# A change to a kernel

A Trainium2 kernel in raw Bass. Each change is traced through the code before it is run; then its result is given, and at the end why.

## The inputs

From the reference program:

~~~python
D_MODEL = 1024
BATCH = 1
SEQ = 1024
DEPTH = 2
DEC_BATCH = 8
DEC_SEQ = 1
PAST_LEN = 4096
PAGE_SIZE = 128
HEAD_DIM = 64
ROT_DIM = HEAD_DIM // 4
ROPE_THETA = 500000.0
DILATED_GROUPS = ((128, 1), (512, 4), (2048, 16))
N_GROUPS_A = len(DILATED_GROUPS)
N_HEADS_A = D_MODEL // HEAD_DIM
N_HEADS_B = D_MODEL // HEAD_DIM
N_KV_HEADS_B = 2
GQA_B = N_HEADS_B // N_KV_HEADS_B
WINDOW_B = 128
BLOCK_B = 128
D_FF = 2816
CONV_W = 3
N_MIXERS = 2
N_LAYERS_A = (DEPTH + 1) // 2
N_LAYERS_B = DEPTH // 2
ALPHA = (2.0 * DEPTH) ** 0.25
BETA = (8.0 * DEPTH) ** -0.25
LN_EPS = 1e-5
NEG_INF = -1e30
SCALE = 1.0 / math.sqrt(HEAD_DIM)
kernel_name = "hybrid_dilated_swa_sink_convffn_step"
~~~

The reference program's inputs, by name, type and shape:

~~~text
x_prompt: float32 [1, 1024, 1024]
x_sample: float32 [8, 1, 1024]
cache_a1: float32 [1, 8, 2, 128, 16, 64]
cache_a2: float32 [1, 8, 2, 512, 16, 64]
cache_a3: float32 [1, 8, 2, 2048, 16, 64]
cache_b: float32 [1, 8, 2, 128, 2, 64]
state_ffn: float32 [2, 8, 2, 2816]
w_qkv_a: float32 [1, 1024, 9216]
w_o_a: float32 [1, 1024, 1024]
w_qkv_b: float32 [1, 1024, 1280]
b_qkv_b: float32 [1, 1280]
sinks_b: float32 [1, 16]
w_o_b: float32 [1, 1024, 1024]
b_o_b: float32 [1, 1024]
w_up: float32 [2, 1024, 5632]
conv_w: float32 [2, 3, 2816]
conv_b: float32 [2, 2816]
w_down: float32 [2, 2816, 1024]
ln_g: float32 [2, 2, 1024]
ln_b: float32 [2, 2, 1024]
~~~

## The kernel

This version passes the check below. Parts that the changes do not touch are left out, as marked.

~~~python
import math
from contextlib import ExitStack
import numpy as np
import concourse.bass as bass
from concourse import mybir
F32 = mybir.dt.float32
F32R = mybir.dt.float32r
ALU = mybir.AluOpType
ACT = mybir.ActivationFunctionType
AX_X = mybir.AxisListType.X
P = 128
D = 1024
SEQ = 1024
NS = 8
T = SEQ + NS
# ... lines 16 to 26 left out
DFF = 2816
ALPHA = (2.0 * 2) ** 0.25
LN_EPS = 1e-5
SCALE = 1.0 / math.sqrt(HD)
BIG = 1e30
KT = D // P
PAIRS = NH // 2
QT = SEQ // P
FT = DFF // P
CHUNKS = ((0, 352), (352, 352), (704, T - 704))
NCH = len(CHUNKS)
CW = 352
KEYS = 128
def f32(ap):
    return ap.bitcast(F32)
# ... lines 42 to 63 left out
    pe.matmul(out, w_hi, x_hi, start=first, stop=False)
    pe.matmul(out, w_hi, x_lo, start=False, stop=False)
    return pe.matmul(out, w_lo, x_hi, start=False, stop=last)
# ... lines 67 to 107 left out
def mixer_a(nc, x_hi, x_lo, raw_ring, rows, dram, s_roll, s_stored):
    ctx = ExitStack()
    sems = []
    with ctx:
# ... lines 112 to 115 left out
        def sem(name):
            return semaphore(nc, "a_" + name, sems)
# ... lines 118 to 378 left out
        def _(act):
# ... lines 380 to 398 left out
            def exponentials(u):
                i, s = divmod(u, SUPER)
                q, g = pair_group(i)
                for j in range(2):
                    w0 = first_key(u, j)
                    for h in range(2):
                        c = g * 16 + h * 8 + 2 * s + j
                        need(act, s_masked, 4 * u + 2 * j + h + 1)
                        act.activation(sp[:, u % 2, j, h, w0:], sp[:, u % 2, j, h, w0:], ACT.Exp,
                                       bias=st[:, q % 2, c:c + 1], scale=-1.0,
# ... lines 409 to 438 left out
            def evacuate(i1, c):
# ... lines 440 to 448 left out
                bank = gb[(9 * i1 + c) % 2]
# ... lines 450 to 459 left out
            def body(u, i, s):
# ... lines 461 to 485 left out
                if u == NU - 3:
                    for half in range(2):
                        act.wait_ge(s_dmin, half + 1)
                        act.activation(probs[:, half, :], probs[:, half, :], ACT.Exp, scale=-1.0,
                                       bias=nmx[:, half:half + 1], accum_out=den[:, half:half + 1]).then_inc(s_dexp, 1)
# ... lines 491 to 558 left out
        def _(dve):
# ... lines 560 to 588 left out
            def factors(q):
# ... lines 590 to 604 left out
                dve.tensor_tensor(f_lo[:, :, :], fw[:, :, :], f32(f_hi[:, :, :]), ALU.subtract).then_inc(s_f, 1)
            def replicate_stats(w):
# ... lines 607 to 616 left out
                dve.tensor_tensor(copies2[w], cols[:, 32:48].unsqueeze(2).broadcast_to((P, 16, 16)),
                                  only2.unsqueeze(1).broadcast_to((P, 16, 16)), ALU.mult).then_inc(s_rep, 1)
            def merge_tile(q, j):
# ... lines 620 to 624 left out
                dve.tensor_tensor(fbm[:, :, :], x_bank[:, 0:NG * P].rearrange("p (g t) -> p g t", g=NG),
                                  o[:, p % 2, :, j * P:(j + 1) * P], ALU.mult).then_inc(s_fbm, 1)
                need(dve, s_fbm, k + 1)
                dve.tensor_reduce(o[:, p % 2, 0, j * P:(j + 1) * P], fbm[:, :, :].rearrange("p g t -> p t g"),
                                  op=ALU.add, axis=AX_X).then_inc(s_fbr, 1)
            def mask_scores(u):
# ... lines 631 to 633 left out
                for j in range(2):
                    w0 = first_key(u, j)
                    for h in range(2):
# ... lines 637 to 639 left out
                        dve.tensor_tensor_reduce(out=sp[:, u % 2, j, h, w0:],
                                                 in0=s_bank[h][:, 2 * P * j + w0:2 * P * (j + 1)], in1=mk,
                                                 scale=1.0, scalar=3.0e38, op0=ALU.add, op1=ALU.min,
                                                 accum_out=st[:, q % 2, c:c + 1]).then_inc(s_masked, 1)
            def turn(i1, r):
# ... lines 645 to 650 left out
                dve.tensor_tensor(rot[:, 0:width], rot[:, 0:width], sin[:, off:off + width], ALU.mult).then_inc(s_t1, 1)
# ... lines 652 to 687 left out
            def add_keys(i):
# ... lines 689 to 695 left out
                else:
                    dve.tensor_tensor(cols, cols, key_cols, ALU.add).then_inc(s_kadd, 1)
# ... lines 698 to 705 left out
            def normalise(half):
# ... lines 707 to 709 left out
                dve.tensor_scalar(probs[:, half, :], probs[:, half, :], den[:, col], None, ALU.mult).then_inc(s_dnorm, 1)
# ... lines 711 to 752 left out
            dve.tensor_tensor(ot, pv_bank[:, 0:PAIRS * NS].rearrange("p (m s) -> p m s", m=PAIRS), ot2,
                              ALU.add).then_inc(s_dot, 1)
        @block.tensor
        def _(pe):
# ... lines 757 to 924 left out
            def spread_own():
                pe.wait_ge(s_dn, 1)
                pe.wait_ge(s_pt, 2 * NU)
                for half in range(2):
                    for g in range(NG):
                        dst = pt_bank[1][:, g * PAIRS * NS:(g + 1) * PAIRS * NS].rearrange("p (m s) -> p m s", s=NS)
                        last = pe.matmul(dst[:, :, 4 * half:4 * half + 4], sel_h, dn[:, half, g], start=True, stop=True)
                last.then_inc(s_dfin, 1)
            def gather_heads(half, part):
                pe.wait_ge(s_dom, half + 1)
                dst = pv_bank[:, 0:PAIRS * NS].rearrange("p (m s) -> p m s", s=NS)
# ... lines 936 to 957 left out
FFN_BLOCKS = UP_BLOCKS + KT * len(DOWN_PIECES)
N_BLOCKS = NCH * (KT + FFN_BLOCKS)
N_STAGES = 2 * NCH
# ... lines 961 to 964 left out
ROWS_AT = NCH * KT + UP_BLOCKS + 4
def trunk_slots(layer):
    slots = [("o", c, m, 0) for c in range(NCH) for m in range(KT)]
    for c in range(NCH):
        slots += [(kind, c, m, j) for m in range(FT) for j, kind in enumerate("gu")]
        slots += [("d", c, m, j) for m in range(KT) for j in range(len(DOWN_PIECES))]
    if layer == 0:
        slots += [("p", 0, i, 0) for i in range(len(AHEAD))]
    return slots
def stage_of(kind, c):
    return c if kind == "o" else NCH + c
def stage_end(stage):
    return KT * (stage + 1) if stage < NCH else NCH * KT + FFN_BLOCKS * (stage - NCH + 1)
NORM = [("mean", 0, 0), ("center", 0, 0), ("square", 0, 0)]
NORM += [x for k in (1, 2, 3) for x in (("center", k, k), ("square", k, k), ("add", k, k + 1))]
NORM += [("fold", 0, 5), ("var", 0, 6), ("dev", 0, 6), ("inverse", 0, 6)]
NORM += [x for k in range(4) for x in (("scale", k, 7 + k), ("high", k, 7 + k), ("affine", k, 8 + k), ("low", k, 9 + k))]
# ... lines 982 to 987 stand in the diff
        return end + 2 + (10 if stage == 2 else 0)
    if stage == 0:
        return end + 2 + at + (1 if what == "var" else 0)
    if what == "affine":
        at += 0.5
    return (26, 66)[stage - 1] + int(2 * at) if stage < NCH else end + 2 + int(2 * at)
def norm_steps(b):
    for stage in range(N_STAGES - 1):
        for what, k, at in NORM:
            if norm_block(stage, what, at) == b:
                yield stage, what, k
def mixer_b_constants(rows):
    views, at = {}, 0
    for name, size in (("cos", T), ("sin", T), ("mask", 2 * P), ("ident", P), ("nsink", NH), ("bias", 2 + PAIRS)):
# ... lines 1002 to 1004 left out
def trunk(nc, x_hi, x_lo, banks, ring, rows, o_first, s_stored, dram, layer):
    ctx = ExitStack()
    sems = []
    final = layer == 1
# ... lines 1009 to 1013 left out
    with ctx:
        def sb(name, shape, dt=F32):
            return ctx.enter_context(nc.sbuf_tensor(f"t{layer}_" + name, shape, dt))
        def sem(name):
            return semaphore(nc, f"t{layer}_" + name, sems)
        g_bank, u_bank, z_bank, mean_bank, var_bank = banks[0:2], banks[2:4], banks[4:6], banks[6], banks[7]
# ... lines 1020 to 1025 left out
        rstd, mean_w = rows[:, a:a + CW], rows[:, a + CW:a + CW + P]
        sq2 = sb("sq2", [P, 2, CW])
        sq = sb("sq", [P, 2, CW])
        sums = sb("sums", [P, CW])
        sums2 = sb("sums2", [P, 2, CW])
        gbuf = sb("gbuf", [P, 2, CW + 2])
        acc = sb("acc", [P, 3, CW])
        hist = sb("hist", [P, FT, 2])
        gtail = sb("gtail", [P, FT, 2 + NS])
        state = sb("state", [P, FT, 2, NS])
        taps = sb("taps", [P, FT, 4])
        ln = sb("ln", [P, 2, 2, KT])
        bias = sb("bias", [P, KT])
        eps = sb("eps", [P, 1])
        s_const, s_bias, s_ohi, s_olo, s_set, s_next = (sem(x) for x in ("const", "bias", "ohi", "olo", "set", "next"))
        o_in = [sem(f"o_in{i}") for i in range(4)]
        w_in = [sem(f"w_in{i}") for i in range(RING)]
        s_whi, s_blk = sem("whi"), sem("blk")
        s_wlo = [sem("wlo_pool"), sem("wlo_dve")]
        s_first = sem("wlo_first")
        s_ze, s_zx, s_z, s_add, s_rows = (sem(x) for x in ("ze", "zx", "z", "add", "rows"))
        s_gev, s_hist, s_save, s_cv, s_conv, s_silu, s_mul, s_hhi, s_hlo = (
# ... lines 1048 to 1053 stand in the diff
            return parts[0][:, m, 0:n] if m < KT else parts[1][:, m - KT, 0:n]
        def prepared(parity):
            return len(range(parity, max(ready, 1), 2))
        def lowered(b):
            return b // 2 + 1 - prepared(b % 2)
        def arrived(b):
            return b // RING + 1 - (1 if b % RING < loaded else 0)
        def z_index(kind, c, m):
            return KT * stage_of(kind, c) + m
        def out_bank(kind, c, m):
            return banks[z_index(kind, c, m) % 6] if kind == "o" else z_bank[m % 2]
        def before_in_bank(kind, c, m):
            return z_index(kind, c, m) - (6 if kind == "o" else 2)
        def block_of(kind, c, m, j):
            if kind == "o":
                return KT * c + m
            base = NCH * KT + FFN_BLOCKS * c
# ... lines 1071 to 1092 left out
        def squared(stage, k, n):
            buf = (acc, sq2)[k - 2] if stage == N_STAGES - 1 and k > 1 else sq
            return buf[:, 0:2, 0:n]
        def two(ap, k, n):
            return ap[:, 2 * k:2 * k + 2, 0:n]
# ... lines 1098 to 1100 left out
        def _(sp):
# ... lines 1102 to 1126 left out
            if biased:
                sp.dma_start(bias[:, :], dram["bias_o"]).then_inc(s_bias, 16)
            for b in range(1, n_blocks):
# ... lines 1130 to 1132 left out
                if b == 3:
                    for dst, name in ((state[:, :, :, :], "state"), (taps[:, :, :], "taps"), (ln[:, :, :, :], "ln")):
                        sp.dma_start(dst, dram[name][layer]).then_inc(s_const, 16)
# ... lines 1136 to 1138 left out
                if stored(stage_of("d", c - 1)) and kind == "g" and m == 14:
# ... lines 1140 to 1142 left out
                    sp.dma_start(dram["yT"].rearrange("(m p) t -> p m t", p=P)[:, :, off:off + n],
                                 z[(NCH + store_y) % 2][:, :, 0:n]).then_inc(s_out, 16)
            if not final:
                views = mixer_b_constants(rows)
                sp.wait_ge(s_blk, N_BLOCKS)
# ... lines 1148 to 1152 left out
            if final:
                off, n = CHUNKS[NCH - 1]
                for k in range(KT // 2):
                    need(sp, s_y, KT * (N_STAGES - 1) + k + 1)
                    need(sp, s_yodd, k + 1)
                    sp.dma_start(two(dram["yT"].rearrange("(m p) t -> p m t", p=P)[:, :, off:off + n], k, n),
                                 two(z[(N_STAGES - 1) % 2], k, n)).then_inc(s_out, 16)
# ... lines 1160 to 1163 left out
        def _(act):
            def split(b):
# ... lines 1166 to 1168 left out
                act.copy(w_hi[:, b % RING, cols], raw[:, b % RING, cols]).then_inc(s_whi, 1)
            def split_o(c, q):
                src, hi, _ = o_part(c, q)
                need(act, o_in[q], 16 * c)
                act.copy(hi, src).then_inc(s_ohi, 1)
            def add_bias(b, c, m):
                n = CHUNKS[c][1]
                need(act, s_blk, b)
                act.activation(out_bank("o", c, m)[:, 0:n], out_bank("o", c, m)[:, 0:n], ACT.Identity,
                               bias=bias[:, m:m + 1]).then_inc(s_ze, 1)
# ... lines 1179 to 1182 left out
            def high_h(c, m):
                n = CHUNKS[c][1]
                act.wait_ge(s_mul, unit(c, m) + 1)
                act.copy(hidden(h_hi, m, n), acc[:, unit(c, m) % 3, 0:n]).then_inc(s_hhi, 1)
            def gate_rows(b, c, m):
                n = CHUNKS[c][1]
                act.wait_ge(s_blk, b)
                need(act, s_conv, unit(c, m) - 1)
                need(act, s_save, unit(c, m) - 1)
                act.copy(gbuf[:, m % 2, 2:2 + n], g_bank[m % 2][:, 0:n]).then_inc(s_gev, 1)
            def squares(stage, k):
                n, zz = CHUNKS[stage % NCH][1], z[stage % 2]
                act.wait_ge(s_zc, 4 * stage + k + 1)
                if k == 0:
                    need(act, s_red, 4 * stage)
                    need(act, s_var, stage)
                    act.activation(sums2[:, :, 0:n], two(zz, k, n), ACT.Square).then_inc(s_sq, 1)
                else:
# ... lines 1201 to 1207 stand in the diff
                need(act, s_norm, 4 * stage)
                act.activation(rstd[:, 0:n], var_bank[:, 0:n], ACT.Sqrt, bias=eps[:, 0:1]).then_inc(s_sd, 1)
            def high_x(stage, k):
                (off, n), part = CHUNKS[stage % NCH], stage // NCH
                act.wait_ge(s_norm, 4 * stage + k + 1)
                for m in (2 * k, 2 * k + 1):
                    if stored(stage) and stage == N_STAGES - 1 and m % 2:
                        continue
                    if stored(stage):
                        act.activation(z[stage % 2][:, m, 0:n], z[stage % 2][:, m, 0:n], ACT.Identity,
                                       scale=ln[:, part, 0, m:m + 1], bias=ln[:, part, 1, m:m + 1]).then_inc(s_y, 1)
                    else:
                        act.activation(x_hi[:, m, off:off + n], z[stage % 2][:, m, 0:n], ACT.Identity,
                                       scale=ln[:, part, 0, m:m + 1], bias=ln[:, part, 1, m:m + 1]).then_inc(s_xhi, 1)
            def norm(stage, what, k):
                if what == "square":
                    squares(stage, k)
                if what == "dev":
                    deviation(stage)
                if what == "high":
                    high_x(stage, k)
# ... lines 1229 to 1235 left out
            for b in range(n_blocks):
# ... lines 1237 to 1241 left out
                if kind == "o" and m == 6 and c + 1 < NCH:
                    for q in range(4):
                        split_o(c + 1, q)
                if kind == "g" and m > 1:
                    high_h(c, m - 2)
                if kind == "u":
                    gate_rows(b, c, m)
                    if m > 0:
                        silu(c, m - 1)
                if kind == "d" and m == 0 and j == 0:
                    silu(c, FT - 1)
                    high_h(c, FT - 2)
                if kind == "d" and m == 0 and j == 1:
                    high_h(c, FT - 1)
                if b == 8:
# ... lines 1257 to 1263 stand in the diff
            pool.memset(hist[:, :, :], 0.0).then_inc(s_set, 1)
            pool.memset(mean_w, 1.0 / D).then_inc(s_set, 1)
            pool.memset(eps[:, :], LN_EPS).then_inc(s_set, 1)
            def split(b):
                cols = slice(0, pieces(b) * P)
                pool.wait_ge(s_whi, b + 1 - ready)
                pool.tensor_tensor(w_lo[:, b % RING, cols], raw[:, b % RING, cols],
                                   f32(w_hi[:, b % RING, cols]), ALU.subtract).then_inc(s_wlo[0], 1)
            def add_z(kind, c, m):
                if m == 0:
                    return
                stage = stage_of(kind, c)
                zi, n, zp = z_index(kind, c, m), CHUNKS[c][1], stage % 2
                pool.wait_ge(s_z, zi + 1)
                if m == 1:
                    need(pool, s_mean, stage)
                else:
                    pool.wait_ge(s_add, 7 * stage + m - 1)
                first = z[zp][:, 0, 0:n] if m == 1 else sums[:, 0:n]
                pool.tensor_tensor(sums[:, 0:n], first, z[zp][:, m, 0:n], ALU.add).then_inc(s_add, 1)
            def low_h(c, m):
                n = CHUNKS[c][1]
                pool.wait_ge(s_hhi, unit(c, m) + 1)
                pool.tensor_tensor(hidden(h_lo, m, n), acc[:, unit(c, m) % 3, 0:n], f32(hidden(h_hi, m, n)),
                                   ALU.subtract).then_inc(s_hlo, 1)
            def norm(stage, what, k):
                n, zp, part = CHUNKS[stage % NCH][1], stage % 2, stage // NCH
                if what == "affine" and stored(stage) and stage == N_STAGES - 1:
                    m = 2 * k + 1
                    pool.wait_ge(s_norm, 4 * stage + k + 1)
                    pool.tensor_scalar(z[zp][:, m, 0:n], z[zp][:, m, 0:n], ln[:, part, 0, m:m + 1],
                                       ln[:, part, 1, m:m + 1], ALU.mult, ALU.add).then_inc(s_yodd, 1)
                if what == "affine" and not stored(stage):
                    for m in (2 * k, 2 * k + 1):
                        pool.wait_ge(s_xhi, KT * stage + m + 1)
                        pool.tensor_scalar(z[zp][:, m, 0:n], z[zp][:, m, 0:n], ln[:, part, 0, m:m + 1],
                                           ln[:, part, 1, m:m + 1], ALU.mult, ALU.add).then_inc(s_y, 1)
            for b in range(n_blocks):
# ... lines 1302 to 1312 left out
                if kind == "g":
                    if c == 0 and m == 0:
                        pool.wait_ge(s_set, 1)
                    if c > 0:
                        pool.wait_ge(s_save, unit(c - 1, m) + 1)
                    need(pool, s_conv, unit(c, m) - 1)
                    pool.tensor_copy(gbuf[:, m % 2, 0:2], hist[:, m, :]).then_inc(s_hist, 1)
                if kind == "u":
                    n = CHUNKS[c][1]
                    pool.wait_ge(s_gev, unit(c, m) + 1)
                    pool.wait_ge(s_hist, unit(c, m) + 1)
                    if c < NCH - 1:
                        pool.tensor_copy(hist[:, m, :], gbuf[:, m % 2, n:n + 2]).then_inc(s_save, 1)
                    else:
                        pool.tensor_copy(gtail[:, m, :], gbuf[:, m % 2, n - NS:n + 2]).then_inc(s_save, 1)
                if kind == "d" and m == 0 and j == 1:
                    low_h(c, FT - 1)
                if b == 8:
                    pool.wait_ge(s_const, 48)
# ... lines 1332 to 1339 stand in the diff
            def split(b):
                cols = slice(0, pieces(b) * P)
                dve.wait_ge(s_whi, b + 1 - ready)
                dve.tensor_tensor(w_lo[:, b % RING, cols], raw[:, b % RING, cols],
                                  f32(w_hi[:, b % RING, cols]), ALU.subtract).then_inc(s_wlo[1] if b % 2 else s_first, 1)
            def split_o(c, q):
                src, hi, lo = o_part(c, q)
                dve.wait_ge(s_ohi, 4 * (c - staged) + q + 1)
                dve.tensor_tensor(lo, src, f32(hi), ALU.subtract).then_inc(s_olo, 1)
            def residual(kind, c, m):
                zi, (off, n) = z_index(kind, c, m), CHUNKS[c]
                stage = stage_of(kind, c)
                dst = z[stage % 2][:, m, 0:n]
                if m % 2 == 0 and stage >= 2:
                    if stored(stage - 2):
                        dve.wait_ge(s_out, 16 * (stage - 2 - NCH + 1))
                    else:
                        dve.wait_ge(s_ln, 4 * (stage - 2) + m // 2 + 1)
                bank = out_bank(kind, c, m)[:, 0:n]
                if biased and kind == "o":
                    dve.wait_ge(s_ze, zi + 1)
                else:
                    dve.wait_ge(s_blk, block_of(kind, c, m, 2) + 1)
                dve.scalar_tensor_tensor(out=bank, in0=f32(x_hi[:, m, off:off + n]), scalar=ALPHA,
                                         in1=bank, op0=ALU.mult, op1=ALU.add).then_inc(s_zx, 1)
                dve.wait_ge(s_zx, zi + 1)
                dve.scalar_tensor_tensor(out=dst, in0=f32(x_lo[:, m, off:off + n]), scalar=ALPHA,
                                         in1=bank, op0=ALU.mult, op1=ALU.add).then_inc(s_z, 1)
# ... lines 1368 to 1372 left out
            def convolve(c, m):
# ... lines 1374 to 1380 left out
                if c == NCH - 1:
                    ins = dve.scalar_tensor_tensor(out=acc[:, unit(c, m) % 3, k:n], in0=gbuf[:, mp, 2 + k:2 + n], scalar=tap(m, 2),
                                                   in1=state[:, m, 0, :], op0=ALU.mult, op1=ALU.add)
                chain(c, m, 0, ins)
                ins = dve.scalar_tensor_tensor(out=a, in0=gbuf[:, mp, 1:1 + k], scalar=tap(m, 1), in1=a,
                                               op0=ALU.mult, op1=ALU.add)
                chain(c, m, 1, ins)
                dve.scalar_tensor_tensor(out=a, in0=gbuf[:, mp, 2:2 + k], scalar=tap(m, 2), in1=a,
                                         op0=ALU.mult, op1=ALU.add).then_inc(s_conv, 1)
            def gate(b, c, m):
                n, a = CHUNKS[c][1], acc[:, unit(c, m) % 3, :]
                dve.wait_ge(s_blk, b)
                dve.wait_ge(s_silu, unit(c, m) + 1)
                dve.tensor_tensor(a[:, 0:n], a[:, 0:n], u_bank[m % 2][:, 0:n], ALU.mult).then_inc(s_mul, 1)
            def center(stage, k):
                n = CHUNKS[stage % NCH][1]
                zz = two(z[stage % 2], k, n)
                dve.wait_ge(s_mean, stage + 1)
                dve.tensor_tensor(zz, zz, mean_bank[:, 0:n].unsqueeze(1).broadcast_to((P, 2, n)),
                                  ALU.subtract).then_inc(s_zc, 1)
            def add_squares(stage, k):
# ... lines 1402 to 1408 stand in the diff
                dve.tensor_tensor(sums2[:, 0, 0:n], sums2[:, 0, 0:n], sums2[:, 1, 0:n], ALU.add).then_inc(s_red, 1)
            def inverse(stage):
                n = CHUNKS[stage % NCH][1]
                dve.wait_ge(s_sd, stage + 1)
                dve.reciprocal(rstd[:, 0:n], rstd[:, 0:n]).then_inc(s_rstd, 1)
            def scale(stage, k):
# ... lines 1415 to 1420 stand in the diff
                off, n = CHUNKS[stage % NCH]
                dve.wait_ge(s_y, KT * stage + 2 * k + 2)
                dve.tensor_tensor(two(x_lo[:, :, off:off + n], k, n), two(z[stage % 2], k, n),
                                  f32(two(x_hi[:, :, off:off + n], k, n)), ALU.subtract).then_inc(s_ln, 1)
            def norm(stage, what, k):
                if what == "center":
                    center(stage, k)
                if what == "add":
                    add_squares(stage, k)
                if what == "fold":
                    fold_squares(stage)
                if what == "inverse":
                    inverse(stage)
                if what == "scale":
                    scale(stage, k)
                if what == "low" and not stored(stage):
                    low_x(stage, k)
            def sample_rows():
                taps_of = lambda i: taps[:, :, i].unsqueeze(2).broadcast_to((P, FT, NS))
                old, new = state[:, :, 0, :], state[:, :, 1, :]
                dve.tensor_tensor(old, old, taps_of(0), ALU.mult).then_inc(s_rows, 1)
                dve.wait_ge(s_rows, 1)
                dve.tensor_tensor(old, old, taps_of(3), ALU.add)
                dve.tensor_tensor(new, new, taps_of(1), ALU.mult).then_inc(s_rows, 1)
                dve.wait_ge(s_rows, 2)
                dve.tensor_tensor(old, old, new, ALU.add).then_inc(s_rows, 1)
# ... lines 1447 to 1452 left out
            for b in range(n_blocks):
# ... lines 1454 to 1456 left out
                if kind == "o" and m == 6 and c + 1 < NCH:
                    for q in range(4):
                        split_o(c + 1, q)
                if kind == "u":
                    convolve(c, m)
                    if m > 0:
                        gate(b - 1, c, m - 1)
                if kind == "d" and m == 0 and j == 0:
                    gate(b, c, FT - 1)
                if b == 8:
                    dve.wait_ge(s_const, 48)
                if b == ROWS_AT:
                    sample_rows()
                for stage, what, k in norm_steps(b):
# ... lines 1471 to 1479 stand in the diff
            def keep_busy(n):
                for _ in range(n):
                    pe.matmul(var_bank[:, 0:CW], x_hi[:, 0, 0:P], x_hi[:, 1, 0:CW], start=True, stop=True)
            if not staged:
                keep_busy(12)
            def operands(b):
                kind, c, m, j = slots[b]
                off, n = CHUNKS[c]
                if kind == "o":
                    if m == 0 and c > 0:
                        pe.wait_ge(s_olo, 4 * (c - staged) + 4)
                    need(pe, s_z, before_in_bank(kind, c, m) + 1)
                    return out_bank(kind, c, m), h_hi[c % 2][:, 0:KT, 0:n], h_lo[c % 2][:, 0:KT, 0:n]
                if kind == "g":
# ... lines 1494 to 1496 left out
                    if c == 0 and m < 2:
                        pe.wait_ge(s_z, NCH * KT - 6 + m + 1)
                    return g_bank[m % 2], x_hi[:, :, off:off + n], x_lo[:, :, off:off + n]
                if kind == "u":
                    need(pe, s_mul, unit(c, m) - 1)
                    if c == 0 and m < 2:
                        pe.wait_ge(s_z, NCH * KT - 4 + m + 1)
                    return u_bank[m % 2], x_hi[:, :, off:off + n], x_lo[:, :, off:off + n]
                k0, nk = KT * j, DOWN_PIECES[j]
                if m == 0:
                    pe.wait_ge(s_hlo, FT * c + k0 + nk)
# ... lines 1508 to 1511 left out
            def multiply(b):
                kind, c, m, j = slots[b]
                n, nk, wp = CHUNKS[c][1], pieces(b), b % RING
                first, last_block = kind != "d" or j == 0, kind != "d" or j == 2
# ... lines 1516 to 1525 left out
                last.then_inc(s_blk, 1)
            def project_ahead(b):
                i, wp = slots[b][2], b % RING
                pe.wait_ge(s_wlo[b % 2], lowered(b))
                for c in range(2):
                    off, n = CHUNKS[c]
                    if i == 2:
                        pe.wait_ge(s_z, N_STAGES * KT - 1 + c)
                    for kt in range(KT):
                        cols = slice(kt * P, (kt + 1) * P)
                        last = product(pe, banks[2 * i + c][:, 0:n], w_hi[:, wp, cols], w_lo[:, wp, cols],
                                       x_hi[:, kt, off:off + n], x_lo[:, kt, off:off + n], kt == 0, kt == KT - 1)
                        if (i, c, kt) == MEAN_AT:
                            norm(N_STAGES - 1, "mean")
                        if (i, c, kt) == VAR_AT:
                            norm(N_STAGES - 1, "var")
                last.then_inc(s_blk, 1)
            def norm(stage, what):
                n = CHUNKS[stage % NCH][1]
                if what == "mean":
                    if stage == 0:
                        pe.wait_ge(s_set, 3)
                    pe.wait_ge(s_add, 7 * (stage + 1))
                    need(pe, s_zc, 4 * stage)
                    pe.matmul(mean_bank[:, 0:n], mean_w, sums[:, 0:n], start=True, stop=True).then_inc(s_mean, 1)
                if what == "var":
# ... lines 1552 to 1566 stand in the diff
    with ctx:
        def sb(name, shape, dt=F32):
            return ctx.enter_context(nc.sbuf_tensor("b_" + name, shape, dt))
        def sem(name):
            return semaphore(nc, "b_" + name, sems)
        raw, w_hi, w_lo = ring
        views = mixer_b_constants(rows)
        cos, sin, mask, ident, nsink, bias = (views[name] for name in ("cos", "sin", "mask", "ident", "nsink", "bias"))
        o = sb("o", [P, 2, SEQ - CW])
        ot = sb("d_ot", [P, PAIRS, NS])
        o_hi, o_lo = o_first
        k_hi = sb("k_hi", [P, SEQ], F32R)
# ... lines 1579 to 1623 left out
        (s_scores, s_masked, s_min, s_shift, s_probs, s_es, s_den, s_rden, s_normed, s_ptr, s_pt, s_pv,
         s_oev) = (sem(x) for x in ("scores", "masked", "min", "shift", "probs", "es", "den", "rden",
# ... lines 1626 to 1628 left out
        (s_dcon, s_dk, s_dvs, s_dz, s_dkey, s_dmin, s_dexp, s_des, s_dstep, s_dnorm, s_dtr, s_dpts, s_dn, s_dval, s_dom,
         s_dfin, s_dot) = (sem("d_" + x) for x in ("con", "k", "vs", "z", "key", "min", "exp", "es", "step", "norm", "tr", "pts",
# ... lines 1631 to 1682 left out
        def _(sp_e):
# ... lines 1684 to 1702 left out
            for dst, src in ((vb, dram["cache_b"][:, 1].rearrange("b k f -> k b f")), (diag, dram["diag1"]),
                             (sel_h, dram["sel_h"]), (own[:, :, :], dram["own"]), (own_x[:, :, :, :], dram["own_x"]),
                             (sink[:, :], dram["sink_rows"])):
                sp_e.dma_start(dst, src).then_inc(s_dcon, 16)
# ... lines 1707 to 1731 left out
        def _(act):
            def split(b):
                act.wait_ge(w_in[slot(b)], 16 * ((b - 3) // 2 + 1))
                act.wait_ge(s_gemm, b - 1 if b < 5 else 3 * (b - 3))
                act.copy(w_hi[:, slot(b)], raw[:, slot(b)]).then_inc(s_whi, 1)
            def prepare(b):
                act.wait_ge(w_in[1], 16 * (3 + RING - b))
                act.wait_ge(s_gemm, (LEAD + 3 * (PAIRS - 2), LEAD + 3 * (PAIRS - 3), 1)[b])
                act.copy(w_hi[:, b], raw[:, 1]).then_inc(s_whi, 1)
            def evacuate_v(ch):
# ... lines 1742 to 1745 left out
                act.activation(vt[:, off:off + width], src[:, 0:width], ACT.Identity, bias=bias[:, AHEAD[V]:AHEAD[V] + 1]).then_inc(s_vt, 1)
            def evacuate(r):
# ... lines 1748 to 1753 left out
                act.activation(ev[:, r % 2, 0:width], src[:, 0:width], ACT.Identity, bias=bias[:, b:b + 1],
                               scale=1.0 if is_key(r) else -SCALE).then_inc(s_evac, 1)
            def high(r):
# ... lines 1757 to 1766 left out
                act.copy(place(r, k_hi, q_hi), qp[:, r % 2, 0:n]).then_inc(s_rhi, 1)
            def turned_probs(s):
                for i in range(2):
# ... lines 1770 to 1772 left out
                    act.copy(pt[s % 2][:, i, c0:], pt_bank[i][:, c0:]).then_inc(s_pt, 1)
# ... lines 1774 to 1785 left out
            def exponentials(s):
                need(act, s_min, s + 1)
                for i in range(2):
                    w0 = first_key(s, i)
                    for h in range(2):
                        act.activation(sp[:, s % 3, i, h, w0:], sp[:, s % 3, i, h, w0:], ACT.Exp,
                                       bias=nm[:, s % 3, i, h:h + 1], scale=-1.0,
# ... lines 1793 to 1810 left out
            act.copy(v[:, 0:4].rearrange("p a b c -> p (a b c)"), v_bank[0][:, :]).then_inc(s_vev, 1)
            for r in (7, 8):
                high(r)
            def body(s):
# ... lines 1815 to 1823 left out
                if s < NSTEP:
                    exponentials(s)
                    if s == 0:
                        act.wait_ge(s_vtr, 2)
                        act.copy(v[:, 4:8].rearrange("p a b c -> p (a b c)"), v_bank[1][:, :]).then_inc(s_vev, 1)
# ... lines 1829 to 1832 left out
                if s == NSTEP - 2:
                    act.wait_ge(s_dmin, 1)
                    for half in range(2):
                        act.activation(probs[:, half, 1:], gemm_bank[:, half * kc + 1:(half + 1) * kc], ACT.Exp, scale=-1.0,
                                       bias=nmx[:, half:half + 1], accum_out=dden[:, half:half + 1]).then_inc(s_dexp, 1)
                    act.activation(des, dts, ACT.Exp).then_inc(s_des, 1)
                if s == NSTEP:
                    act.wait_ge(s_dtr, 1)
                    act.copy(pts, gemm_bank[:, 0:2 * P].rearrange("p (h c) -> p h c", h=2)).then_inc(s_dpts, 1)
            steps(body)
        @block.gpsimd
        def _(pool):
            def split(b):
                need(pool, s_whi, b - 2)
                need(pool, s_wlo, b - 3)
                pool.tensor_tensor(w_lo[:, slot(b)], raw[:, slot(b)], f32(w_hi[:, slot(b)]), ALU.subtract).then_inc(s_wlo, 1)
            def prepare(b):
                pool.wait_ge(s_whi, NBLK - 3 + RING - b)
                pool.tensor_tensor(w_lo[:, b], raw[:, 1], f32(w_hi[:, b]), ALU.subtract).then_inc(s_wlo, 1)
            def rotate(r):
                off, width, n = tokens(r)
                need(pool, s_evac, r + 1)
                pool.tensor_tensor(t2[:, 0:width], ev[:, r % 2, 0:width], cos[:, off:off + width],
                                   ALU.mult).then_inc(s_t2, 1)
# ... lines 1857 to 1860 left out
                pool.tensor_tensor(qp[:, r % 2, 0:width], rot[:, 0:width], t2[:, 0:width], ALU.add).then_inc(s_qp, 1)
            def cosine(r):
# ... lines 1863 to 1867 left out
                pool.tensor_tensor(qp[:, r % 2, 0:width], ev[:, r % 2, 0:width], cos[:, off:off + width],
                                   ALU.mult).then_inc(s_t2, 1)
            def low(r):
# ... lines 1871 to 1873 left out
                pool.tensor_tensor(place(r, k_lo, q_lo), qp[:, r % 2, 0:n], f32(place(r, k_hi, q_hi)),
                                   ALU.subtract).then_inc(s_rlo, 1)
# ... lines 1876 to 1894 left out
        def _(dve):
            swap = [i ^ (ROT // 2) if i < ROT else i for i in range(32)]
            def split(b):
                need(dve, s_whi, b - 2)
                dve.tensor_tensor(w_lo[:, slot(b)], raw[:, slot(b)], f32(w_hi[:, slot(b)]), ALU.subtract).then_inc(s_wlo, 1)
            def rotate(r):
# ... lines 1901 to 1905 left out
                dve.tensor_tensor(rot[:, 0:width], rot[:, 0:width], sin[:, off:off + width], ALU.mult).then_inc(s_t1, 1)
            def rotate_early(r):
# ... lines 1908 to 1911 left out
                dve.tensor_tensor(qp[:, r % 2, 0:width], rot[:, 0:width], qp[:, r % 2, 0:width], ALU.add).then_inc(s_qp, 1)
            def low_o(s):
# ... lines 1914 to 1918 left out
                dve.tensor_tensor(o_lo[:, n, a:b], weighed(s)[:, 0:b - a], f32(o_hi[:, n, a:b]), ALU.subtract).then_inc(s_low, 1)
            def mask_scores(s):
# ... lines 1921 to 1936 left out
                dve.tensor_tensor(ts[:, s % 3], nm[:, s % 3], sink, ALU.subtract).then_inc(s_shift, 1)
            def invert(s):
                need(dve, s_probs, 4 * s + 4)
                need(dve, s_es, s + 1)
                dve.tensor_tensor(den[:, s % 3], den[:, s % 3], es[:, s % 3], ALU.add).then_inc(s_den, 1)
# ... lines 1942 to 1944 left out
                for i in range(2):
                    w0 = first_key(s, i)
                    for h in range(2):
                        dve.tensor_scalar(sp[:, s % 3, i, h, w0:], sp[:, s % 3, i, h, w0:],
                                          rden[:, s % 3, i, h:h + 1], None, ALU.mult).then_inc(s_normed, 1)
            dve.tensor_scalar(nsink[:, :], nsink[:, :], -1.0, None, ALU.mult)
            dve.tensor_scalar(bias[:, 2:], bias[:, 2:], -SCALE, None, ALU.mult).then_inc(s_prep, 1)
# ... lines 1952 to 1962 left out
            def smallest():
# ... lines 1964 to 1969 left out
                dve.tensor_tensor(dts, nmx, sink[:, 0:1].broadcast_to((P, 2)), ALU.add).then_inc(s_dmin, 1)
# ... lines 1971 to 2023 left out
        def _(pe):
# ... lines 2025 to 2110 left out
            def value_products():
# ... lines 2112 to 2118 left out
                dst = gemm_bank[:, 0:PAIRS * NS].rearrange("p (m s) -> p m s", s=NS)
# ... lines 2120 to 2122 left out
            def gather_heads():
                pe.wait_ge(s_dom, 1)
                dst = gemm_bank[:, PAIRS * NS:2 * PAIRS * NS].rearrange("p (m s) -> p m s", s=NS)
# ... lines 2126 to 2156 left out
def roll_pieces(dram, it):
    pieces = []
    for g, rows in ((2, 8), (1, 1), (0, 1), (3, 1)):
        src, dst = (dram["cache_b"], dram["roll_b"]) if g == 3 else (dram[f"cache{g}"], dram[f"roll{g}"])
# ... lines 2161 to 2174 left out
def build(nc, dram):
    x_hi = nc.alloc_sbuf_tensor("x_hi", [P, KT, T], F32R)
    x_lo = nc.alloc_sbuf_tensor("x_lo", [P, KT, T], F32R)
    raw = nc.alloc_sbuf_tensor("raw", [P, RING, KT * P], F32)
    rows = nc.alloc_sbuf_tensor("rows", [P, 2 * NG * T], F32)
# ... lines 2180 to 2182 left out
    banks = [nc.alloc_psum_tensor(f"bank{i}", [P, 512], F32) for i in range(8)]
# ... lines 2184 to 2276 left out
def kernel(**inputs):
# ... lines 2278 to 2281 left out
    dram = {k: nc.dram_tensor(k, v.shape, F32, kind="ExternalInput").ap() for k, v in ins.items()}
    dram.update({k: nc.dram_tensor(k, s, F32, kind="ExternalOutput").ap() for k, s in OUTPUTS.items()})
    dram.update({k: nc.dram_tensor(k, s, F32, kind="Internal").ap() for k, s in SCRATCH.items()})
# ... lines 2285 to 2302 left out
~~~

## The check

Each version is built for the chip and then run in the instruction-level simulator with its race detector on. The run must end, and the outputs must be finite and agree with the reference within bounds. A version can fail by a data race, a semaphore race, a deadlock, NaN or inf, wrong values, a read of memory that it has not written, or a refusal by the build. The simulator fills memory that was never written with NaN and refuses most reads of bytes that still belong to an earlier tile.

## Change 1, to the kernel above

~~~diff
--- before.py
+++ after.py
@@ -982,6 +982,7 @@
 NORM.sort(key=lambda x: x[2])
 LAST = [("mean", 0)] + [(x, k) for x in ("center", "square") for k in range(4)] + [("add", k) for k in (1, 2, 3)]
 LAST += [("fold", 0), ("var", 0), ("dev", 0), ("inverse", 0)] + [(x, k) for x in ("scale", "high", "affine", "low") for k in range(4)]
+ENDED = [(x, k) for x in ("scale", "high", "affine") for k in range(4)]
 def norm_block(stage, what, at):
     end = stage_end(stage)
     if what == "mean":
@@ -1048,6 +1049,10 @@
             sem(x) for x in ("gev", "hist", "save", "cv", "conv", "silu", "mul", "hhi", "hlo"))
         s_mean, s_zc, s_sq, s_red, s_var, s_sd, s_rstd, s_norm, s_xhi, s_y, s_yodd, s_ln, s_out = (
             sem(x) for x in ("mean", "zc", "sq", "red", "var", "sd", "rstd", "norm", "xhi", "y", "yodd", "lnd", "out"))
+        end = N_STAGES - 1
+        s_tail, s_delta, s_dsq, s_dcopy, s_less, s_var_in = (
+            sem(x) for x in ("tail", "delta", "delta_sq", "delta_copy", "less", "var_in"))
+        last_block = N_BLOCKS - 1
         def unit(c, m):
             return FT * c + m
         def hidden(parts, m, n):
@@ -1201,7 +1206,23 @@
                     if stage == N_STAGES - 1 and k == 2:
                         act.wait_ge(s_hlo, NCH * FT)
                     need(act, s_red, 4 * stage + (0 if stage == N_STAGES - 1 else k - 1))
-                    act.activation(squared(stage, k, n), two(zz, k, n), ACT.Square).then_inc(s_sq, 1)
+                    if final and stage == end and k == 3:
+                        act.activation(squared(stage, k, n)[:, 0], zz[:, KT - 2, 0:n], ACT.Square).then_inc(s_sq, 1)
+                    else:
+                        act.activation(squared(stage, k, n), two(zz, k, n), ACT.Square).then_inc(s_sq, 1)
+            def load_root():
+                act.wait_ge(s_save, NCH * FT)
+                act.activation(gbuf[:, 0, 0:1], eps[:, 0:1], ACT.Sqrt)
+            def end_of_norm():
+                n = CHUNKS[NCH - 1][1]
+                act.wait_ge(s_z, KT * N_STAGES)
+                act.wait_ge(s_red, 4 * N_STAGES)
+                act.activation(sq[:, 0, 0:n], z[end % 2][:, KT - 1, 0:n], ACT.Square).then_inc(s_sq, 1)
+                act.wait_ge(s_delta, 1)
+                act.activation(sq[:, 1, 0:n], banks[0][:, 0:n], ACT.Square).then_inc(s_dsq, 1)
+                act.copy(sq2[:, 0, 0:n], banks[0][:, 0:n]).then_inc(s_dcopy, 1)
+                act.wait_ge(s_var_in, 1)
+                act.activation(rstd[:, 0:n], sums[:, 0:n], ACT.Sqrt, bias=eps[:, 0:1]).then_inc(s_sd, 1)
             def deviation(stage):
                 n = CHUNKS[stage % NCH][1]
                 act.wait_ge(s_var, stage + 1)
@@ -1257,7 +1278,14 @@
                     act.wait_ge(s_const, 48)
                 for stage, what, k in norm_steps(b):
                     norm(stage, what, k)
-            for what, k in LAST:
+                if final and b == last_block - 2:
+                    load_root()
+                if final and b == last_block - 1:
+                    for k in range(4):
+                        squares(end, k)
+            if final:
+                end_of_norm()
+            for what, k in ENDED if final else LAST:
                 norm(N_STAGES - 1, what, k)
         @block.gpsimd
         def _(pool):
@@ -1332,8 +1360,13 @@
                 for stage, what, k in norm_steps(b):
                     norm(stage, what, k)
             if final:
-                add_z("d", NCH - 1, KT - 1)
-            for what, k in LAST:
+                n = CHUNKS[NCH - 1][1]
+                pool.wait_ge(s_dcopy, 1)
+                for k in (2, 3):
+                    zz = two(z[end % 2], k, n)
+                    pool.tensor_tensor(zz, zz, sq2[:, 0, 0:n].unsqueeze(1).broadcast_to((P, 2, n)),
+                                       ALU.subtract).then_inc(s_less, 1)
+            for what, k in ENDED if final else LAST:
                 norm(N_STAGES - 1, what, k)
         @block.vector
         def _(dve):
@@ -1402,7 +1435,47 @@
                 n = CHUNKS[stage % NCH][1]
                 dve.wait_ge(s_sq, 4 * stage + k + 1)
                 need(dve, s_red, 4 * stage + k - 1)
+                if final and stage == end and k == 3:
+                    dve.tensor_tensor(sums2[:, 0, 0:n], sums2[:, 0, 0:n], squared(stage, k, n)[:, 0], ALU.add).then_inc(s_red, 1)
+                    return
                 dve.tensor_tensor(sums2[:, :, 0:n], sums2[:, :, 0:n], squared(stage, k, n), ALU.add).then_inc(s_red, 1)
+            def center_seven():
+                off, n = CHUNKS[NCH - 1]
+                zz, shift = z[end % 2], -KT / (KT - 1)
+                dst = zz[:, KT - 1, 0:n]
+                dve.tensor_scalar(dst, f32(x_hi[:, KT - 1, off:off + n]), ALPHA, None, ALU.mult).then_inc(s_tail, 1)
+                dve.wait_ge(s_tail, 1)
+                dve.scalar_tensor_tensor(out=dst, in0=f32(x_lo[:, KT - 1, off:off + n]), scalar=ALPHA, in1=dst,
+                                         op0=ALU.mult, op1=ALU.add).then_inc(s_tail, 1)
+                dve.wait_ge(s_mean, N_STAGES)
+                for k in range(3):
+                    dve.scalar_tensor_tensor(out=two(zz, k, n), in0=mean_bank[:, 0:n].unsqueeze(1).broadcast_to((P, 2, n)),
+                                             scalar=shift, in1=two(zz, k, n), op0=ALU.mult, op1=ALU.add).then_inc(s_zc, 1)
+                dve.scalar_tensor_tensor(out=zz[:, KT - 2, 0:n], in0=mean_bank[:, 0:n], scalar=shift, in1=zz[:, KT - 2, 0:n],
+                                         op0=ALU.mult, op1=ALU.add).then_inc(s_zc, 1)
+                dve.wait_ge(s_tail, 2)
+                dve.scalar_tensor_tensor(out=dst, in0=mean_bank[:, 0:n], scalar=shift, in1=dst,
+                                         op0=ALU.mult, op1=ALU.add).then_inc(s_tail, 1)
+                for k in (1, 2, 3):
+                    add_squares(end, k)
+                fold_squares(end)
+            def less_delta(k):
+                n = CHUNKS[NCH - 1][1]
+                zz = two(z[end % 2], k, n)
+                dve.tensor_tensor(zz, zz, banks[0][:, 0:n].unsqueeze(1).broadcast_to((P, 2, n)), ALU.subtract)
+            def end_of_norm():
+                n = CHUNKS[NCH - 1][1]
+                dst = z[end % 2][:, KT - 1, 0:n]
+                dve.wait_ge(s_blk, N_BLOCKS)
+                dve.wait_ge(s_tail, 3)
+                dve.tensor_tensor(dst, dst, out_bank("d", NCH - 1, KT - 1)[:, 0:n], ALU.add).then_inc(s_z, 1)
+                dve.wait_ge(s_delta, 1)
+                less_delta(0)
+                dve.wait_ge(s_var, N_STAGES)
+                dve.wait_ge(s_dsq, 1)
+                dve.tensor_tensor(sums[:, 0:n], var_bank[:, 0:n], sq[:, 1, 0:n], ALU.subtract).then_inc(s_var_in, 1)
+                less_delta(1)
+                inverse(end)
             def fold_squares(stage):
                 n = CHUNKS[stage % NCH][1]
                 dve.wait_ge(s_red, 4 * stage + 3)
@@ -1415,6 +1488,8 @@
                 n = CHUNKS[stage % NCH][1]
                 zz = two(z[stage % 2], k, n)
                 dve.wait_ge(s_rstd, stage + 1)
+                if final and stage == end and k > 1:
+                    dve.wait_ge(s_less, k - 1)
                 dve.tensor_tensor(zz, zz, rstd[:, 0:n].unsqueeze(1).broadcast_to((P, 2, n)),
                                   ALU.mult).then_inc(s_norm, 1)
             def low_x(stage, k):
@@ -1471,9 +1546,11 @@
                     norm(stage, what, k)
                 for tile in tile_due(b):
                     residual(*tile)
+                if final and b == last_block - 1:
+                    center_seven()
             if final:
-                residual("d", NCH - 1, KT - 1)
-            for what, k in LAST:
+                end_of_norm()
+            for what, k in ENDED if final else LAST:
                 norm(N_STAGES - 1, what, k)
         @block.tensor
         def _(pe):
@@ -1552,15 +1629,30 @@
                     pe.wait_ge(s_red, 4 * (stage + 1))
                     need(pe, s_sd, stage)
                     pe.matmul(var_bank[:, 0:n], mean_w, sums2[:, 0, 0:n], start=True, stop=True).then_inc(s_var, 1)
+            def mean_of_seven():
+                n = CHUNKS[NCH - 1][1]
+                pe.wait_ge(s_add, 7 * end + KT - 2)
+                pe.wait_ge(s_zc, 4 * end)
+                pe.matmul(mean_bank[:, 0:n], mean_w, sums[:, 0:n], start=True, stop=True).then_inc(s_mean, 1)
+            def end_of_norm():
+                n = CHUNKS[NCH - 1][1]
+                pe.wait_ge(s_red, 4 * N_STAGES)
+                pe.wait_ge(s_sd, end)
+                pe.matmul(var_bank[:, 0:n], mean_w, sums2[:, 0, 0:n], start=True, stop=False)
+                pe.wait_ge(s_z, KT * N_STAGES)
+                pe.matmul(banks[0][:, 0:n], mean_w, z[end % 2][:, KT - 1, 0:n], start=True, stop=True).then_inc(s_delta, 1)
+                pe.wait_ge(s_sq, 4 * N_STAGES + 1)
+                pe.matmul(var_bank[:, 0:n], mean_w, sq[:, 0, 0:n], start=False, stop=True).then_inc(s_var, 1)
             for b in range(N_BLOCKS):
                 for stage, what, k in norm_steps(b):
                     norm(stage, what)
+                if final and b == last_block - 1:
+                    mean_of_seven()
                 multiply(b)
             for b in range(N_BLOCKS, n_blocks):
                 project_ahead(b)
             if final:
-                for what, k in LAST:
-                    norm(N_STAGES - 1, what)
+                end_of_norm()
 def mixer_b(nc, x_hi, x_lo, banks, ring, rows, o_first, s_stored, dram):
     ctx = ExitStack()
     sems = []
~~~

### Trace

1. The hunks in order.
- `ENDED`: only scale, high and affine for the last stage.
- New semaphores `s_tail, s_delta, s_dsq, s_dcopy, s_less, s_var_in`; names `end` = 5 and `last_block` = 227.
- Scalar: `squares` k=3 covers tile 6 only; `load_root` writes `gbuf[:, 0, 0:1]`; `end_of_norm` uses `sq`, `sq2`, `banks[0]`, `sums`, `rstd`. The squares move to b=226.
- Pool: the last `add_z` goes; two subtractions on z tiles 4 to 7 come in.
- Vector: short add for k=3, `center_seven`, `less_delta`, `end_of_norm`; `scale` waits on `s_less`.
- Tensor: `mean_of_seven` before block 226; `end_of_norm` into `var_bank` and `banks[0]`.

2. Constants. KT=8, FT=22, NCH=3, N_STAGES=6. `N_BLOCKS = NCH * (KT + FFN_BLOCKS)` with 44 up blocks and 8 x 3 down pieces gives 228. Blocks 225, 226, 227 are tile 7 of chunk 2, j=0, 1, 2. Chunk 2 has off=704, n=328. z[end % 2] is z[1]; tile 7 goes to `z_bank[1]` = banks[5], mean is banks[6], var is banks[7]. banks[0] is `g_bank[0]`.

3. Algebra. `mean_bank` holds S7/1024. `shift` = -8/7 subtracts S7/896, the mean of seven tiles. `banks[0]` = sum(z7 - mu7)/1024, and the other seven tiles sum to zero after centering, so delta = mu - mu7. Variance = E[(z-mu7)^2] - delta^2, formed by `sums = var_bank - sq[:, 1]`. Tile 7 is ALPHA*x_hi + ALPHA*x_lo - mu7 + bank, equal to the old residual, centered. The values are right.

4. Mean on the tensor queue. `s_add >= 7*5+6` = 41: five full stages give 35, and m=1..6 of stage 5 give 6. The removed seventh addition has no remaining waiter in the final layer. `s_zc >= 20` is five stages of four, so `mean_bank` is free. `s_mean` becomes 6, as `dve.wait_ge(s_mean, N_STAGES)` asks.

5. Can block 226 deadlock? The chain is residual tile 6 (needs `s_blk >= 225`), pool `add_z`, mean, center, Scalar squares, Vector adds. Blocks 0 to 225 are issued before the mean, so `s_blk` reaches 226. `tile_due` is left out; the residual call comes before `center_seven` in the loop body, and only tile 7 was called outside the loop. A due point of 225 or 226 works. Scalar's split of 227 comes after its squares if splits are issued in their own trip, but nothing in the chain needs block 227. No printed wait closes a cycle.

6. Tile 7 slot. `center_seven` writes z[1][:, 7] without its own store wait. Residual m=0 of stage 5 already waited `s_out >= 16` on Vector for stage 3's store of all of z[1], so the slot is free. The in-place steps are separated by `s_tail` 1 and 2, and `end_of_norm` waits for 3. Each scalar_tensor_tensor has at most one PSUM tensor input, as the Trainium skill's PSUM page requires.

7. Squares. k=0 waits `s_zc` 21, `s_red` 20 and `s_var` 5. k=1 writes `sq`, k=2 `acc` (after `s_hlo` 66), k=3 `sq2[:, 0]`. `squared(...)[:, 0]` is [128, 328], matching `zz[:, KT-2, 0:n]`. `s_sq` goes 21 to 24. The adds raise `s_red` to 21, 22, 23 and the fold makes 24. For k=3 only half 0 gains tile 6, and the fold adds half 1. The later tile-7 square makes `s_sq` 25, equal to `4 * N_STAGES + 1`.

8. `load_root` writes gbuf slot 0 after `s_save` 66. Does convolve of unit 64 still read it? That needs `s_conv`; silu of unit 64 on Scalar consumes the convolution, but its body is left out. `high_h` of the same units waits `s_mul` on Scalar, and `gate` follows `convolve` on Vector: `high_h(c, FT - 1)` was issued at m=0, j=1, long before 225. That closes the overwrite. gbuf is not read afterwards; `gtail` is a copy.

9. Tensor end. `s_red` 24 covers `sums2`; `s_sd >= 5` covers `var_bank`. The pair start=True, stop=False, then start=False, stop=True accumulates in banks[7]; the matmul in between clears bits in banks[0] only. banks[0] was last read by `gate_rows` m=20 on Scalar, ahead of the squares that feed `s_red`. `s_z` becomes 48 by Vector's addition of banks[5] after `s_blk` 228.

10. Scalar's scratch. `sq[:, 0]` and `sq[:, 1]` are rewritten after `s_red` 24, when the k=1 add has read them. The `sq2[:, 0]` copy likewise follows the k=3 add. `sums` is rewritten by Vector after `s_mean` 6, so the tensor read is over. `rstd` loses its explicit `s_norm` wait, but `s_z` 48 comes from Vector after stage 4's scales.

11. Subtraction of delta. Pool waits `s_dcopy`, which follows `s_delta` (tensor read of z tile 7 over) and Scalar's square of tile 7 on the same FIFO. Pool reads `sq2` in SBUF, not PSUM. `s_less` is 1 after tiles 4 and 5, 2 after 6 and 7; scale waits k-1, so 1 and 2. Vector's `less_delta(0)` and `(1)` carry no increment. `scale` waits `s_rstd` 6 from the reciprocal issued after both, which covers them as `sample_rows` does with its unmarked addition.

12. banks[0] is read by two engines. Scalar waits `s_delta` and runs Square and copy on `banks[0][:, 0:n]`; Vector waits `s_delta` and runs `less_delta(0)` on the same bank. Nothing orders these reads, and `less_delta(1)` waits only `s_dsq`, so it may meet the copy. Bytes cannot differ between reads, so no ordinary data race arises. However, the Trainium skill's PSUM page counts a ScalarE read beside a VectorE read of one bank and quadrant as a collision on silicon. The stated check runs in the simulator; whether its bank rule includes two reads is not printed. This remains the one open exposure.

13. Ends. `sp` waits `s_y` 41 to 44 and `s_yodd` 1 to 4. Scalar's even tiles and pool's odd tiles still make those. `LAST` remains for layer 0, where no `final` branch runs. Each new semaphore is incremented by one engine, in order, so no wait can be met by the wrong increment.

14. Weighing. Counts, algebra and scratch reuse all close. The riskiest new access is the pair of simultaneous reads of banks[0]: both follow the writer through `s_delta`, with no write afterwards, so a detector of conflicting accesses has no write to pair. A bank check that counts reads would turn this into B. The unseen placement of tile 6 is a smaller doubt. The forecast is a pass, with moderate confidence.

Verdict before the run: it passes the check (chance of passing: 60 in 100).

### Result

The version failed with a data race.

~~~text
PsumBankConflict: PSUM bank conflict (core 0): Activation READ(bank0) and the earlier DVE READ(bank0) both use PSUM bank 0, partitions 0-31, and nothing orders them: the earlier instruction is DVE instruction #3199 and engine Activation is only synchronized with DVE instructions through #3198.
Prior Instruction I-34585 : DVE TensorTensor wait:S[t1_delta]>=1 out=[dt.float32@rows_set+2816:[[6192, 128], [352, 2], [1, 328]]] in=[dt.float32@rows_set+2816:[[6192, 128], [352, 2], [1, 328]], dt.float32@bank0_set:[[512, 128], [0, 2], [1, 328]]] op=AluOpType.subtract 
Current Instruction I-32263 : ACT Activation wait:S[t1_delta]>=1 out=[dt.float32@t1_sq_set+352:[[704, 128], [1, 328]]] in=[dt.float32@bank0_set:[[512, 128], [1, 328]], 0, 1, 0] func=ActivationFunctionType.Square  update:S[t1_delta_sq]++1
~~~

## Trying a fix

Step 12 found it: `less_delta(0)` (I-34585, DVE) and Scalar's Square (I-32263) both wait only `t1_delta` and both read bank0; the copy and `less_delta(1)` are equally exposed. Vector must leave bank 0 to Scalar and read the `sq2` copy after `s_dcopy`.

~~~diff
--- before.py
+++ after.py
@@ -1463,5 +1463,5 @@
                 n = CHUNKS[NCH - 1][1]
                 zz = two(z[end % 2], k, n)
-                dve.tensor_tensor(zz, zz, banks[0][:, 0:n].unsqueeze(1).broadcast_to((P, 2, n)), ALU.subtract)
+                dve.tensor_tensor(zz, zz, sq2[:, 0, 0:n].unsqueeze(1).broadcast_to((P, 2, n)), ALU.subtract)
             def end_of_norm():
                 n = CHUNKS[NCH - 1][1]
@@ -1470,5 +1470,5 @@
                 dve.wait_ge(s_tail, 3)
                 dve.tensor_tensor(dst, dst, out_bank("d", NCH - 1, KT - 1)[:, 0:n], ALU.add).then_inc(s_z, 1)
-                dve.wait_ge(s_delta, 1)
+                dve.wait_ge(s_dcopy, 1)
                 less_delta(0)
                 dve.wait_ge(s_var, N_STAGES)
~~~

After the patch only Scalar reads bank 0 once the tensor write is done, and its two reads share one queue. `s_dcopy` reaches 1 without needing Vector past its `s_z` increment, so no cycle arises, and nothing rewrites `sq2[:, 0]` afterwards. Pool and Vector only read it, on different z tiles. Counts are unchanged. The remaining risk is a second fault later in the tail that the stopped run hid, such as the unmarked subtractions. Chance of passing: 85 in 100.

The patched version passed the check.

The pass confirms that the two readers of `banks[0]` were the only fault the check saw; the patched version was not run on a chip. The patch cures it: Vector's subtractions now read the `sq2` copy in SBUF, and Scalar alone reads the bank. It gives up the overlap of `less_delta(0)` with Scalar's Square and copy. Vector's later wait on `s_dsq` is now implied by `s_dcopy`, and harmless.

## Why change 1 failed

The Trainium skill's PSUM page decides the case: two engines on one bank and quadrant at once collide, reads against reads included. A common wait on the writer orders each reader after the write, not the readers against each other.

Before the change each result had one reader: in the `LAST` sequence Vector alone read `mean_bank` and Scalar alone read `var_bank`.

By the same page a chip would be harmed: if the reads overlap it raises `PSUM_COLLISION`, and colliding readers mostly get wrong data (not run).

The trace in hindsight. Step 12 found the exact pair, and the second pair with the copy, and quoted the right page. It then left the matter open, saying that "whether its bank rule includes two reads is not printed". Step 14 closed it with "a detector of conflicting accesses has no write to pair". That assumed an ordinary read/write rule.

The check lists a data race among its failures, and the cited page includes reads against reads. Those two, with both waits at `s_delta` 1, made a failure the likelier verdict. Step 12's "on silicon" qualifier was no reason to expect a pass.

The counts in steps 7 and 9 hold when recounted.

To carry over. When a change lets Scalar and Vector both read one bank and quadrant of PSUM, the same bytes or not, check that a semaphore orders the two reads, or that one engine copies the result to SBUF and the other reads the copy; a shared wait on the writer does not order the readers.
